# A change to a kernel

A Trainium2 kernel in Tile. Each change is traced through the code before it is run; then its result is given, and at the end why.

## The inputs

From the reference program:

~~~python
D_MODEL = 2048
BATCH = 1
SEQ = 256
DEPTH = 1
N_META = 16
N_HEADS = 8
N_KV_HEADS = 2
HEAD_DIM = 128
ATTN_WIDTH = N_HEADS * HEAD_DIM
KV_WIDTH = N_KV_HEADS * HEAD_DIM
N_IDX_HEADS = 16
IDX_DIM = 64
TOPK_MAX = 256
CONV_WIDTH = D_MODEL // 2
CONV_K = 3
D_FF = 5632
ROPE_THETA = 500000.0
ROT_DIV = 4
Q_BLOCK = 128
EPS = 1e-6
kernel_name = "hybrid_dsa_shortconv_macaron_block"
SPLITS = [ATTN_WIDTH, KV_WIDTH, KV_WIDTH, N_IDX_HEADS * IDX_DIM, IDX_DIM, N_IDX_HEADS,
          CONV_WIDTH, CONV_WIDTH, CONV_WIDTH, D_MODEL, D_MODEL]
IN_COLS = int(sum(SPLITS))
SPLIT_POINTS = [int(v) for v in np.cumsum(SPLITS)[:-1]]
_drawn_inputs = setup_inputs
def setup_inputs(seed: int = 0) -> dict:
    key = jax.random.key(seed)
    ks = jax.random.split(key, 20)
    f32 = jnp.float32
    def w(k, shape, fan_in):
        return jax.random.normal(k, shape, f32) * (fan_in ** -0.5)
    def gain(k, shape):
        return 1.0 + 0.02 * jax.random.normal(k, shape, f32)
    L = DEPTH
    return {
        "x": jax.random.normal(ks[0], (BATCH, SEQ, D_MODEL), f32),
        "meta_tokens": jax.random.normal(ks[1], (N_META, D_MODEL), f32),
        "ffn1_norm_g": gain(ks[2], (L, D_MODEL)),
        "ffn1_w_gate": w(ks[3], (L, D_MODEL, D_FF), D_MODEL),
        "ffn1_w_up": w(ks[4], (L, D_MODEL, D_FF), D_MODEL),
        "ffn1_w_down": w(ks[5], (L, D_FF, D_MODEL), D_FF),
        "mix_norm_g": gain(ks[6], (L, D_MODEL)),
        "w_in": w(ks[7], (L, D_MODEL, IN_COLS), D_MODEL),
        "q_norm_g": gain(ks[8], (L, HEAD_DIM)),
        "k_norm_g": gain(ks[9], (L, HEAD_DIM)),
        "conv_w": w(ks[10], (L, CONV_K, CONV_WIDTH), CONV_K),
        "conv_b": 0.01 * jax.random.normal(ks[11], (L, CONV_WIDTH), f32),
        "w_attn_branch": w(ks[12], (L, ATTN_WIDTH, D_MODEL), ATTN_WIDTH),
        "w_conv_branch": w(ks[13], (L, CONV_WIDTH, D_MODEL), CONV_WIDTH),
        "w_out": w(ks[14], (L, D_MODEL, D_MODEL), D_MODEL),
        "ffn2_norm_g": gain(ks[15], (L, D_MODEL)),
        "ffn2_w_gate": w(ks[16], (L, D_MODEL, D_FF), D_MODEL),
        "ffn2_w_up": w(ks[17], (L, D_MODEL, D_FF), D_MODEL),
        "ffn2_w_down": w(ks[18], (L, D_FF, D_MODEL), D_FF),
    }
def setup_inputs(seed=0):
    import zlib
    import numpy as np
    out = dict(_drawn_inputs(seed))
    spreads = {}
    factors = {'ffn1_norm_g': 4.243,
     'q_norm_g': 84.061,
     'k_norm_g': 27.85,
     'conv_b': 48.138,
     'ffn2_norm_g': 7.819}
    for name, (base, spread) in spreads.items():
        noise = np.random.default_rng([zlib.crc32(name.encode()), seed]).standard_normal(out[name].shape)
        drawn = base * np.exp(spread * noise) if base else spread * noise
        out[name] = __import__('jax').numpy.asarray(drawn.astype(out[name].dtype))
    for name, factor in factors.items():
        out[name] = (out[name] * factor).astype(out[name].dtype)
    return out
~~~

## The kernel

This version passes the check below. Parts that the changes do not touch are left out, as marked.

~~~python
from contextlib import ExitStack
import numpy as np
import concourse.bass as bass
import concourse.tile as tile
from concourse import mybir
from concourse._compat import with_exitstack
F32 = mybir.dt.float32
F32R = mybir.dt.float32r
AF = mybir.ActivationFunctionType
ALU = mybir.AluOpType
AX = mybir.AxisListType
P = 128
D = 2048
# ... lines 14 to 16 left out
FHALF = NF // 2
GROUPS = 6, 5
SEQ = 256
META = 16
T = META + SEQ
H = 8
G = 2
HD = 128
# ... lines 25 to 40 left out
BOTH = META + P + T
NKW = DI + HI
SMALL = 3 * KD + 3 * KC + KC + 2 * HD
ROPE = 2 * 16 + 2 * 8
MM_BUFS = 4
# ... lines 46 to 51 stand in the diff
LATER = LINE - META
# ... lines 53 to 75 stand in the diff
    def __init__(self, nc, raw_pool, split_pool):
        self.nc, self.raw_pool, self.split_pool = nc, raw_pool, split_pool
        self.loads, self.subs = [], []
        self.raw, self.ready = {}, {}
# ... lines 80 to 121 stand in the diff
            if between:
                between.pop(0)()
        self.raw[self.n_loaded] = raw
        self.n_loaded += 1
    def load(self, upto, between=(), queues=()):
        between, queues = list(between), list(queues)
# ... lines 128 to 136 stand in the diff
        while self.n_split < min(upto, len(self.subs)):
            view, kk, width, done = self.subs[self.n_split]
# ... lines 139 to 146 stand in the diff
                (hi[:, i * width : (i + 1) * width], lo[:, i * width : (i + 1) * width]) for i in range(kk)
            ]
            self.n_split += 1
            self.done.update(done)
# ... lines 151 to 169 stand in the diff
        self.first.append((max(self.at + lag - 1, least), fn))
    def run(self, queue, upto):
        due = sorted((w for w in queue if w[0] <= upto), key=lambda w: w[0])
        queue[:] = [w for w in queue if w[0] > upto]
        for _, fn in due:
            fn()
    def next(self):
        if not self.blocks:
# ... lines 178 to 184 stand in the diff
        return self.blocks.pop(0)
    def rest(self):
        out, self.blocks = self.blocks, []
        return out
    def flush(self):
        while self.first or self.waiting:
            at = min(w[0] for w in self.first + self.waiting)
            self.run(self.first, at)
            self.run(self.waiting, at)
# ... lines 194 to 216 left out
):
    nc = tc.nc
    const = ctx.enter_context(tc.tile_pool(name="const", bufs=1))
    raw_pool = ctx.enter_context(tc.tile_pool(name="rawp", bufs=RAW_BUFS))
    split_pool = ctx.enter_context(tc.tile_pool(name="splitp", bufs=SPLIT_BUFS))
# ... lines 222 to 224 left out
    st = Stream(nc, raw_pool, split_pool)
    def chunks(src, i0, i1, width=P):
        for i in range(i0, i1):
            st.add(src[i], RAW // width, width)
    st.add(wgu1[0], RAW // P, P, (4, 8, 12))
    st.add(wgu1[1], RAW // P, P, (4, 8))
# ... lines 231 to 234 left out
    st.add(wkw, KD, NKW)
# ... lines 236 to 240 left out
    chunks(wga, 0, KD * 3 // 2, 512)
    chunks(wo, 0, KD, 512)
    gu = down = 0
    made = []
    scratch = ctx.enter_context(tc.tile_pool(name="scratch", bufs=1, space=bass.MemoryType.DRAM))
# ... lines 246 to 259 stand in the diff
    h = first[:, KD:].rearrange("p (k t) -> p k t", t=T)
    ht = [
        first[:, KD + 4 * T * i :][:, :1024].rearrange("p (j c) -> p j c", j=2) for i in (3, 0, 1, 2)
    ]
    act = const.tile([P, KD, 2, PITCH], F32R, name="act")
    few = const.tile([P, 4, T], F32, name="few")
    ssq, R, R2 = [few[:, 0], few[:, 1]], few[:, 2], few[:, 3]
    rcol = const.tile([P, 3, 32], F32, name="rcol")
    sums = const.tile([P, 4, 2], F32, name="sums")
# ... lines 269 to 272 left out
    ones = const.tile([P, P], F32, name="ones")
    const.tile([P, 88], F32, name="fill")
    tmp.tile([P, 48], F32, name="fill", bufs=1)
    nc.gpsimd.memset(ones, 1.0)
# ... lines 277 to 311 left out
        nc.tensor.matmul(ps, whi, xhi, start=first, stop=False)
        nc.tensor.matmul(ps, whi, xlo, start=False, stop=False)
        nc.tensor.matmul(ps, wlo, xhi, start=False, stop=last)
    def fmajor(ps, xhi, xlo, n):
        for k in range(n):
            whi, wlo = st.next()
            mac(ps, whi, wlo, xhi(k), xlo(k), k == 0, k == n - 1)
    def pair(ps, whi, wlo, x, first, last):
        nc.tensor.matmul(ps.rearrange("p (a t) -> p a t", a=2), whi, x, start=first, stop=False)
        nc.tensor.matmul(ps[:, :SEQ], wlo, x[:, 0, :], start=False, stop=last)
    def paired(ps, x, n):
        for k in range(n):
            whi, wlo = st.next()
            pair(ps, whi, wlo, x(k), k == 0, k == n - 1)
    def tokens(ps_of, x, n):
        k = 0
        while k < n:
            blocks = [st.next()] + st.rest()
            for j, ps in ps_of.items():
                for i, (whi, wlo) in enumerate(blocks):
                    xhi, xlo = x(k + i, j, 0), x(k + i, j, 1)
                    nc.tensor.matmul(ps, xhi, whi, start=k + i == 0, stop=False)
                    nc.tensor.matmul(ps, xhi, wlo, start=False, stop=False)
                    nc.tensor.matmul(ps, xlo, whi, start=False, stop=k + i == n - 1)
            k += len(blocks)
    def trio(ps, x, w, first, last):
# ... lines 338 to 348 stand in the diff
                if tail and i == n - 1:
                    unit = [] if name == "0" else [
                        (c[j, q], of(k + u, j), 2 * u + 1 - q) for j in (1, 2) for q in range(2) for u in range(2)
                    ]
            else:
# ... lines 354 to 362 stand in the diff
        for unit, last in plan:
            blocks = blocks + [st.next()] + st.rest()
            for ps, xx, b in unit:
                trio(ps, xx, blocks[b], id(ps) not in flat[:at], id(ps) not in flat[at + 1 :])
                at += 1
            blocks = [] if unit else blocks
            if last:
                after_mixed()
    def act_tokens(k, j, part):
        t0, n = TT[j]
        return act[:, k, part, LATER + t0 : LATER + t0 + n]
    def joined(out, ps):
        u = tmp.tile([P, T], F32, name="u", tag="sq")[:, :SEQ]
        nc.scalar.activation(u, ps[:, SEQ:], AF.Copy)
        nc.vector.tensor_add(out, ps[:, :SEQ], u)
    def add_to(x, ps, scale, pairs):
        n = x.shape[1]
        nc.vector.scalar_tensor_tensor(x, ps[:, :n], scale, x, op0=ALU.mult, op1=ALU.add)
        if pairs:
            u = tmp.tile([P, T], F32, name="u", tag="sq")[:, :SEQ]
            nc.scalar.activation(u, ps[:, SEQ:], AF.Copy, scale=scale)
            nc.vector.tensor_add(x, x, u)
    def split_into(hi, lo, src):
        nc.scalar.activation(hi, src, AF.Copy)
        nc.vector.tensor_sub(lo, src, hi.bitcast(F32))
    def parts(at):
# ... lines 389 to 391 left out
    def next_act(d, gain, c0, at, by_vector=False):
        x = h[:, d, c0:]
        g = gain[:, d : d + 1]
        hi, lo = (f(d, c0) for f in parts(at))
# ... lines 396 to 399 left out
        nc.vector.scalar_tensor_tensor(lo, x, g, hi.bitcast(F32), op0=ALU.mult, op1=ALU.subtract)
    def square(d, c0):
        x = h[:, d, c0:]
        to = ssq[d % 2][:, c0:]
# ... lines 404 to 407 left out
    def rsqrt(dst, src, shape, scale, view=lambda x: x):
        n, m = shape
        v, y, z = (view(tmp.tile([P, T], F32, name=f"rs_{i}", bufs=1)[:n, :m]) for i in "vyz")
        def root():
            nc.vector.tensor_scalar(v, src, scale, EPS, op0=ALU.mult, op1=ALU.add)
            nc.scalar.activation(z, v, AF.Sqrt)
        def inverse():
            nc.vector.reciprocal(y, z)
            nc.vector.tensor_mul(z, y, y)
            nc.vector.tensor_mul(z, z, v)
            nc.vector.tensor_scalar(z, z, -0.5, 1.5, op0=ALU.mult, op1=ALU.add)
            nc.vector.tensor_mul(dst, y, z)
# ... lines 420 to 422 left out
    def norm(row, lag, cols=False):
        box = {}
        def two(x):
# ... lines 426 to 432 left out
        def inverse():
            box[0][1]()
            if cols:
                nc.vector.tensor_mul(R2, R, R)
                turned(rcol[:, 0], R[:, :32], 0, 0)
                for q in range(4):
                    turned(
                        rcol[:, 1:3], R[:, META:].rearrange("p (j r b) -> p r j b", r=4, b=32)[:, q], q, q
                    )
# ... lines 442 to 445 left out
    def start_tiles(two, n, xhi, xlo):
        four = [two[i // 2][:, i % 2, :] for i in range(4)]
        for k in range(KD):
            for ps in four:
                whi, wlo = st.next()
                mac(ps[:, :n], whi, wlo, xhi(k), xlo(k), k == 0, k == KD - 1)
        return four
    def ffn_features():
        n = T
        xhi, xlo = parts(LATER)
        with tc.tile_pool(name="ffn1", bufs=2, reuse_waits="tile") as fp:
            mid = fp.tile([P, FHALF, 2, PITCH], F32R, name="mid", bufs=1)
            i_hi, i_lo = (mid[:, :, i, PITCH - n :] for i in range(2))
            def gate(pg, box):
                box["t"] = fp.tile([P, n], F32, name="t")
                nc.vector.tensor_mul(box["t"], pg[:, :n], R)
            def silu(box):
                box["s"] = fp.tile([P, n], F32, name="s")
                nc.scalar.activation(box["s"], box["t"], AF.Silu)
            def times(pu, box):
# ... lines 466 to 476 stand in the diff
                        (b22, b22, b12, "sub"), (b12, b12, b11, "sub"), (b11, b22, b11, "add"), (b21, b21, b11, "sub")
                    )[n]
                    getattr(nc.vector, f"tensor_{op}")(to, a, b)
                st.later(load, at)
# ... lines 481 to 488 stand in the diff
            for c in range(2):
                for f in range(FHALF):
                    box = {}
                    side = int(c == 0 and f < 2)
                    if side:
                        if f == 0:
                            four = start_tiles(two, n, xhi, xlo)
# ... lines 496 to 500 left out
                    st.later(lambda box=box: silu(box), 2, least + 1)
                    if not side:
                        fmajor(pu[:, :n], xhi, xlo, KD)
                    st.later(lambda pu=pu, box=box: times(pu, box), 1 + side, least + 1)
                    st.later(lambda f=f, box=box: split_into(i_hi[:, f, :], i_lo[:, f, :], box["v"]), 2 + side, least + 1)
# ... lines 506 to 511 left out
    def turn_columns(mt, s, r):
        for q in range(4):
            turned(
                mt.rearrange("p f (j r b) -> p r j f b", j=2, r=4)[:, r],
# ... lines 516 to 527 stand in the diff
        of_quarter = hold.rearrange("(r f) q j c -> q f r (j c)", r=4)
        for q in range(4):
            nc.gpsimd.dma_start(x[q * 32 : q * 32 + 32], of_quarter[q])
    def turned_block(x, f):
        return x[:, :, :, f * 32 : f * 32 + 32].rearrange("p r j b -> p j r b")
    def ffn_tokens():
# ... lines 534 to 606 stand in the diff
                for _ in range(2):
                    one, two = mm_tile("one"), mm_tile("two")
                    sides.append((aux_tile("three"), one, two))
                x, one, two = sides[turns[0] % 2]
                c = {(1, 0): x[:, 0], (2, 0): x[:, 1], (1, 1): one, (2, 1): two}
# ... lines 612 to 614 left out
            def out_columns(d, j):
                queue = nc.gpsimd if st.n_loaded < len(st.loads) else (nc.sync, nc.scalar)[j - 1]
                queue.dma_start(out[j - 1, :, d * 512 : (d + 1) * 512], ht[d][:, j - 1])
            def half_to(to, x):
# ... lines 619 to 666 stand in the diff
        for d in ks[u]:
            next_act(d, gains[0], 0, LATER, d == 0)
    for u in range(len(ks)):
        if u <= AHEAD:
            features(u)
            st.split(u + 1)
        else:
            st.early(lambda u=u: features(u), u - AHEAD + 1)
    for d in range(KD):
        st.later(lambda d=d: square(d, 0), 5 + d * 7 // KD)
    ffn_features()
    late = {}
    with ExitStack() as mix:
        a_hi, a_lo = parts(LATER)
        mp = mix.enter_context(tc.tile_pool(name="mix", bufs=1, reuse_waits="tile"))
        mw = mix.enter_context(tc.tile_pool(name="mixw", bufs=2, reuse_waits="tile"))
        zz = [mp.tile([P, 1024], F32, name=f"zz{j}", tag=f"zz{j}") for j in range(2)]
        qiT = mp.tile([P, 8, SEQ], F32, name="qiT", tag="tA")
        qT = mp.tile([P, H, SEQ], F32, name="qT", tag="tB")
        ys = mp.tile([P, H, 2, SEQ], F32R, name="ys")
# ... lines 687 to 703 left out
        def rotation(z, j, rows, nh, half, at):
# ... lines 705 to 714 left out
            def sums():
# ... lines 716 to 731 left out
        def keep(i, ps, rows):
            if i % 3 == 0:
                zf[i // 3] = soft_tile("zf").rearrange("p a t -> p (a t)")[:, : 3 * T].rearrange("p (i t) -> p i t", i=3)
            to = zf[i // 3][:rows, i % 3, :]
# ... lines 736 to 757 left out
        def few_turn():
            for q in range(4):
                n = 3 if q < DI // 32 else 2
                to = zk[0].rearrange("p (i c b) -> p c i b", c=4, b=32)[:, q, :n]
                turned(to, zf[0][:, :n, :32], 0, q)
                to = vt[2].rearrange("p (i c b) -> p c i b", c=4, b=32)[:, q]
# ... lines 764 to 778 left out
        def h_norm(m):
            root, inverse = rsqrt(hrr[:, :m], hss[:, :m], (P, m), 1.0 / HD)
# ... lines 781 to 818 left out
        def turn(dst, j):
            px = aux_tile("pqt")
            for c in range(8):
                nc.tensor.transpose(
                    px[:, c // 4, c % 4 * P : (c % 4 + 1) * P], zz[j - 1][:, c * P : (c + 1) * P], ident
                )
            st.later(
                lambda: nc.scalar.activation(
                    dst[:, :, (j - 1) * P : j * P], px.rearrange("p a (c t) -> p (a c) t", t=P), AF.Copy
                )
            )
# ... lines 830 to 840 left out
        def index(p, lag):
            px = aux_tile("pidx")
            for j in (1, 2):
                for a in range(2):
                    nc.tensor.matmul(
                        px[:, a, SIDE[j]],
                        qiT[a * DI : (a + 1) * DI, p, (j - 1) * P : j * P],
                        kall[a * DI : (a + 1) * DI, G, META : META + SEEN[j]],
                        start=True,
                        stop=True,
                    )
            def after():
                r = soft_tile("relu")
                nc.scalar.activation(r, pair_of(px), AF.Relu)
                for a in range(2):
                    hh = 2 * p + a
                    for j in (1, 2):
                        x = acc[:, SIDE[j]]
                        nc.vector.scalar_tensor_tensor(
                            x, r[:, a, SIDE[j]], zk[j][:, 2 * HD + DI + hh : 2 * HD + DI + hh + 1],
                            cbias[:, SIDE[j]] if hh == 0 else x, op0=ALU.mult, op1=ALU.add,
                        )
            st.later(after, lag)
# ... lines 864 to 933 left out
        def values(p0):
            px = aux_tile("ppv")
            for i in range(2):
# ... lines 937 to 944 left out
                to = ys[:, 2 * p : 2 * p + 2]
# ... lines 946 to 999 left out
        def conv_b(c, pb, y):
# ... lines 1001 to 1003 left out
            to = cs[c // 4][:, c % 4]
# ... lines 1005 to 1030 left out
        def attn_merge(g, pbr, sg):
# ... lines 1032 to 1034 left out
            mt = mp.tile([P, 4, SEQ], F32, name="mt", tag="keys")
# ... lines 1036 to 1051 left out
        def turn_h(g, r, q):
            src = h[:, 4 * g : 4 * g + 4, META:].rearrange("p f (j r b) -> p r j f b", j=2, r=4)[:, r]
            dst = (ht[g] if g else spare).rearrange("p j (f q b) -> p q j f b", f=4, q=4)[:, q]
            turned(dst, src, r, q)
        for g in range(4):
            for r in range(4):
                for q in (0, 2):
                    steps.append(lambda g=g, r=r, q=q: (turn_h(g, r, q), turn_h(g, r, q + 1)))
        steps.append(lambda: nc.scalar.activation(ht[0], spare, AF.Copy))
        for branch, merge in ((conv_out, conv_merge), (attn_out, attn_merge)):
            for g in range(4):
                box = {}
                pgt = {j: mm_tile(f"pgt{j}") for j in (1, 2)}
                tokens(pgt, act_tokens, KD)
                st.later(lambda pgt=pgt, box=box: box.update(s=gate(pgt)))
# ... lines 1067 to 1069 left out
        def add_out(g, po, box):
            for j in (1, 2):
                nc.vector.tensor_add(ht[g][:, j - 1], po[j], ht[g][:, j - 1])
            for j in (1, 2):
                junk = late["junk"]()
                nc.scalar.activation(junk, ht[g][:, j - 1], AF.Square, accum_out=sums[:, g, j - 1 : j])
        late["junk"] = lambda: mp.tile([P, 512], F32, name="junk", tag="vts")
# ... lines 1077 to 1084 stand in the diff
                    act[:, d, i, LATER + META :][:, :SEQ].rearrange("p (j r b) -> p j r b", j=2, r=4) for i in range(2)
                )
                gain = gains[2][:, d : d + 1]
                nc.scalar.activation(hi, turned_block(x, f), AF.Copy, scale=gain)
                for j in range(2):
                    nc.vector.scalar_tensor_tensor(
                        lo[:, j], turned_block(x, f)[:, j], gain, hi[:, j].bitcast(F32), op0=ALU.mult, op1=ALU.subtract
                    )
        for g in range(4):
# ... lines 1094 to 1103 stand in the diff
    "wo", "wgu2", "wd2",
]
def _tiles(w, n):
    k, cols = w.shape[0] // P, w.shape[1] // n
    return np.ascontiguousarray(w.reshape(k, P, cols, n).transpose(2, 1, 0, 3)).reshape(cols, P, k * n)
def _chunks(tiles):
    flat = np.ascontiguousarray(tiles.transpose(1, 0, 2)).reshape(P, -1, RAW)
# ... lines 1111 to 1118 left out
def _quads(a, b):
    k = a.shape[1] // 512
    a, b = (x.reshape(P, k // 2, 2, 512).transpose(1, 0, 2, 3) for x in (a, b))
    return np.stack([b[:, :, 0], a[:, :, 0], b[:, :, 1], a[:, :, 1]], 2).reshape(-1, P, RAW)
def _down_quads(w):
    cut = GROUPS[0] * 512
    parts = [_tiles(x, 512) for x in (w[:cut], w[cut:])]
# ... lines 1126 to 1172 left out
    at = np.concatenate([[0], np.cumsum(widths)])
# ... lines 1174 to 1184 left out
def kernel(**inputs):
# ... lines 1186 to 1190 left out
    for name in _INS:
        x = np.ascontiguousarray(laid[name])
        arrays[f"in_{name}_dram"] = x
        args.append(nc.dram_tensor(f"in_{name}_dram", x.shape, mybir.dt.from_np(x.dtype), kind="ExternalInput").ap())
    args.append(nc.dram_tensor("out_0_dram", (SEQ // P, P, D), F32, kind="ExternalOutput").ap())
# ... lines 1196 to 1200 left out
~~~

## The check

Each version is built for the chip and then run in the instruction-level simulator with its race detector on. The run must end, and the outputs must be finite and agree with the reference within bounds. A version can fail by a data race, a semaphore race, a deadlock, NaN or inf, wrong values, a read of memory that it has not written, or a refusal by the build. The simulator fills memory that was never written with NaN and refuses most reads of bytes that still belong to an earlier tile. Tile gives a tile its slot at its first write; tiles of one tag take their slots in the order in which the code first writes them, while other ready work may be reordered; a deadlock over slots is found when the kernel is built.

## Change 1, to the kernel above

~~~diff
--- before.py
+++ after.py
@@ -46,6 +46,7 @@
 RAW_BUFS = 3
 SPLIT_BUFS = 4
 AHEAD = 3
+MORE = 1
 WARM = 4, 4, 1
 LINE = 64
 PITCH = 5 * LINE
@@ -53,23 +54,23 @@
 SUB = 1024
 HALF = 512
 MIXED = 1, 3, 5
-FIRST_MIXED = 5,
-MADE = MIXED
-JOBS_FROM, JOBS_EVERY = 24, 7
+FIRST_MIXED = 3,
+JOBS_FROM, JOBS_EVERY = 24, 5
 DOWN_MIXED = {6: (5, 7, 9), 5: (5, 7)}
 RAW = 2048
-def order(n, mixed, made=()):
+LAG = dict(
+    spread=(0, 0, 0, 1, 1), gather=(0, 0, 0), silu=(1, 1), times=(2, 2), turn=(4, 4), move=12, hi=(27, 27),
+    lo=(28, 28), combos=(29, 29, 32, 32, 33, 33, 36, 36, 36), last_times=(4, 6), last_turn=(8, 11, 14, 14),
+    last_split=16, half=(1, 5), drain=(1, 3, 3), act_combos=(4, 7, 26), factors=(23, 25, 27), out=(1, 2, 4, 17),
+    act_split=(6, 15, 31),
+)
+def order(n, mixed):
     out, i = [], 0
     while i < n:
         if i not in mixed:
             out += [(i, "0"), (i, "1")]
         else:
-            a, b, c, d = [(i, x) for x in ("ABCD" if i in made else "abcd")]
-            if i + 1 in mixed or i + 1 == n:
-                out += [a, b, c, d]
-            else:
-                i += 1
-                out += [a, (i, "0"), b, c, (i, "1"), d]
+            out += [(i, x) for x in "ABCD"]
         i += 1
     return out
 class Stream:
@@ -80,42 +81,28 @@
         self.n_loaded = self.n_split = self.at = 0
         self.blocks, self.waiting, self.steps = [], [], []
         self.first = []
-        self.ring, self.n_ring, self.kept, self.done = [], 0, 0, set()
+        self.kept, self.done = 0, set()
+        self.more, self.turn, self.ahead = [], 0, AHEAD
     def add(self, src, n, width, cuts=()):
         per = min(SUB // width, SUB // P)
         g = len(self.loads)
-        self.loads.append((src, n * width, cuts, 2))
+        self.loads.append((src, n * width, cuts))
         at = [0, *cuts, n] if cuts else [*range(0, n, per), n]
         for a, b in zip(at, at[1:]):
             view = lambda a=a, b=b: self.raw[g][:, a * width : b * width]
             self.subs.append((view, b - a, width, (g,) if b == n else ()))
     def add_part(self, name, src, made=None):
         def load(x):
-            self.loads.append((x, x.shape[1], (), 1))
+            self.loads.append((x, x.shape[1], ()))
             return len(self.loads) - 1
-        if name in "01ABCD":
-            g = load({
-                "0": lambda: src[:, :SUB], "1": lambda: src[:, SUB:], "A": lambda: src[:, HALF : 3 * HALF],
-                "B": lambda: src[:, 3 * HALF :], "C": lambda: made[:, :SUB], "D": lambda: made[:, SUB:],
-            }[name]())
-            n = self.loads[g][1]
-            self.subs.append((lambda: self.raw[g][:, :n], n // HALF, HALF, (g,)))
-        else:
-            if name == "a":
-                self.pair = load(src[:, :SUB]), load(src[:, SUB:])
-            one, two = self.pair
-            view = lambda: self.part(self.raw[one], self.raw[two], name)
-            self.subs.append((view, 1 if name == "d" else 2, HALF, self.pair if name == "b" else ()))
+        if name in "0A":
+            self.own = load(src if name == "0" else src[:, HALF:]), name == "A" and load(made)
+        g = self.own[name in "CD"]
+        a, b = {"0": (0, 2), "1": (2, 4), "A": (0, 2), "B": (2, 3), "C": (0, 2), "D": (2, 4)}[name]
+        self.subs.append((lambda: self.raw[g][:, a * HALF : b * HALF], b - a, HALF, (g,) if name in "1BD" else ()))
     def load_one(self, between=(), queues=()):
-        src, n, cuts, slots = self.loads[self.n_loaded]
-        if slots == 1:
-            tile, half = divmod(self.n_ring, 2)
-            if tile < RAW_BUFS and not half:
-                self.ring.append(self.raw_pool.tile([P, RAW], F32, name="raw"))
-            raw = self.ring[tile % RAW_BUFS][:, half * SUB : half * SUB + SUB]
-            self.n_ring += 1
-        else:
-            raw = self.raw_pool.tile([P, RAW], F32, name="raw")
+        src, n, cuts = self.loads[self.n_loaded]
+        raw = self.raw_pool.tile([P, RAW], F32, name="raw")
         at = [0, *(c * P for c in cuts), n]
         for a, b in zip(at, at[1:]):
             (queues.pop(0) if queues else self.nc.sync).dma_start(raw[:, a:b], src[:, a:b])
@@ -128,9 +115,7 @@
         while self.n_loaded < upto:
             self.load_one(between, queues)
     def fill(self):
-        while self.n_loaded < len(self.loads) and (
-            sum(x[3] for x in self.loads[self.kept : self.n_loaded + 1]) <= 2 * RAW_BUFS
-        ):
+        while self.n_loaded < min(len(self.loads), self.kept + RAW_BUFS):
             self.load_one()
     def split(self, upto):
         nc = self.nc
@@ -139,8 +124,7 @@
             self.fill()
             raw = view()
             n = kk * width
-            hi = self.split_pool.tile([P, SUB], F32R, name="whi")
-            lo = self.split_pool.tile([P, SUB], F32R, name="wlo")
+            hi, lo = self.place()
             nc.scalar.activation(hi[:, :n], raw, AF.Copy)
             nc.vector.tensor_sub(lo[:, :n], raw, hi[:, :n].bitcast(F32))
             self.ready[self.n_split] = [
@@ -151,19 +135,14 @@
             while self.kept in self.done:
                 self.kept += 1
             self.fill()
-    def part(self, one, two, name):
-        sub, add = self.nc.vector.tensor_sub, self.nc.vector.tensor_add
-        b12, b11, b22, b21 = (x[:, i * HALF : (i + 1) * HALF] for x in (one, two) for i in range(2))
-        t3, t2, t4 = (self.mix[:, i * HALF : (i + 1) * HALF] for i in range(3))
-        if name == "a":
-            sub(t3, b22, b12)
-            sub(b12, b12, b11)
-            return two
-        if name == "b":
-            add(t2, t3, b11)
-            sub(t4, b21, t2)
-            return one
-        return self.mix[:, : 2 * HALF] if name == "c" else t4
+    def place(self):
+        if self.more:
+            self.turn = (self.turn + 1) % (SPLIT_BUFS + len(self.more))
+            if self.turn < len(self.more):
+                return self.more[self.turn]
+        return [self.split_pool.tile([P, SUB], F32R, name=n) for n in ("whi", "wlo")]
+    def put(self, fn, slot):
+        (self.waiting if slot % 2 else self.first).append((self.at + slot // 2, fn))
     def later(self, fn, lag=1, least=0):
         self.waiting.append((max(self.at + lag - 1, least), fn))
     def early(self, fn, lag=1, least=0):
@@ -178,7 +157,7 @@
             self.run(self.first, self.at)
             if self.steps:
                 self.steps.pop(0)()
-            self.split(self.at + 1 + AHEAD)
+            self.split(self.at + 1 + self.ahead)
             self.run(self.waiting, self.at)
             self.blocks = self.ready.pop(self.at)
             self.at += 1
@@ -246,14 +225,16 @@
     for n in GROUPS:
         for f in range(n):
             now = MIXED if gu else FIRST_MIXED
-            sums = {i: scratch.tile([P, RAW], F32, name=f"made{gu + i}") for i in now if i in MADE}
-            made += [(gu + i, x) for i, x in sums.items()]
-            for i, name in order(8, now, MADE):
+            sums = {i: scratch.tile([P, RAW], F32, name=f"made{gu + i}") for i in now}
+            made += [(wgu2[gu + i], x) for i, x in sums.items()]
+            for i, name in order(8, now):
                 st.add_part(name, wgu2[gu + i], sums.get(i))
             gu += 8
         for _ in range(2):
+            sums = {i: scratch.tile([P, RAW], F32, name=f"sums{down + i}") for i in DOWN_MIXED[n]}
+            made += [(wd2[down + i], x) for i, x in sums.items()]
             for i, name in order(2 * n, DOWN_MIXED[n]):
-                st.add_part(name, wd2[down + i])
+                st.add_part(name, wd2[down + i], sums.get(i))
             down += 2 * n
     const.tile([P, 16], F32, name="lead")
     first = const.tile([P, KD + KD * T], F32, name="first")
@@ -338,11 +319,11 @@
         nc.tensor.matmul(ps, x(0), w[0], start=first, stop=False)
         nc.tensor.matmul(ps, x(0), w[1], start=False, stop=False)
         nc.tensor.matmul(ps, x(1), w[0], start=False, stop=last)
-    def quads(c, m, x, mixed, n, after_mixed, tail=False, made=()):
+    def quads(c, m, x, mixed, n, after_mixed, tail=False):
         def of(k, j):
             return lambda part: x(k, j, part)
         plan, joined = [], []
-        for i, name in order(n, mixed, made):
+        for i, name in order(n, mixed):
             k = 2 * i
             if name in "01":
                 unit = [(c[j, q], of(k + int(name), j), 1 - q) for j in (1, 2) for q in (1, 0)]
@@ -354,9 +335,9 @@
                 s1, s2, s3, s4 = (lambda part, q=q, i=i: mixed[i](q, part) for q in range(4))
                 p1, p2, p3, p4 = (m[1], of(k, 1)), (c[1, 0], of(k + 1, 1)), (c[1, 1], s4), (c[2, 0], of(k + 1, 2))
                 p5, p6, p7 = (m[5], s1), (m[6], s2), (m[7], s3)
-                unit = dict(a=(p3, p2), b=(p5, p1), c=(p7, p6), d=(p4,), A=(p1, p3), B=(p2,), C=(p5, p6), D=(p7, p4))
+                unit = dict(A=(p1, p3), B=(p2,), C=(p5, p6), D=(p7, p4))
                 unit = [(*p, b) for b, p in enumerate(unit[name])]
-            plan.append((unit, i == max(mixed) and name in "dD"))
+            plan.append((unit, i == max(mixed) and name == "D"))
         flat = [id(p[0]) for unit, _ in plan for p in unit]
         at = 0
         blocks = []
@@ -466,11 +447,13 @@
                 box["v"] = fp.tile([P, n], F32, name="v")
                 nc.vector.tensor_mul(box["v"], pu[:, :n], R)
                 nc.vector.tensor_mul(box["v"], box["v"], box["s"])
-            def job(i, to, at):
+            def job(src, to, at):
                 box = {}
                 def load():
                     box["x"] = fp.tile([P, RAW], F32, name="made", bufs=3)
-                    nc.gpsimd.dma_start(box["x"], wgu2[i])
+                    if at < JOBS_FROM + 3 * JOBS_EVERY:
+                        nc.vector.tensor_copy(box["x"][:, :1], ones[:, :1])
+                    nc.gpsimd.dma_start(box["x"], src)
                 def sums(n):
                     b12, b11, b22, b21 = (box["x"][:, i * HALF : (i + 1) * HALF] for i in range(4))
                     to, a, b, op = (
@@ -481,8 +464,8 @@
                 for n in range(4):
                     st.later(lambda n=n: sums(n), at + JOBS_EVERY + n)
                 st.later(lambda: nc.gpsimd.dma_start(to, box["x"]), at + JOBS_EVERY + 4)
-            for at, (i, to) in enumerate(made):
-                job(i, to, JOBS_FROM + at * JOBS_EVERY)
+            for i, (src, to) in enumerate(made):
+                job(src, to, JOBS_FROM + i * JOBS_EVERY)
             two = [aux_tile(f"start{i}") for i in range(2)]
             norm(two[0][:, :, T : T + T // 2], 13)
             least = st.at + 14
@@ -516,12 +499,11 @@
                 s.rearrange("p j (f q b) -> p q j f b", f=4, q=4)[:, q],
                 q, r,
             )
-    def turn_blocks(x, s):
-        for j in range(2):
-            nc.vector.transpose(
-                x[:, :, j].rearrange("p q (f b) -> p f q b", f=4),
-                s[:, j].rearrange("p (f q b) -> p f q b", q=4, f=4),
-            )
+    def turn_block(x, s, j):
+        nc.vector.transpose(
+            x[:, :, j].rearrange("p q (f b) -> p f q b", f=4),
+            s[:, j].rearrange("p (f q b) -> p f q b", q=4, f=4),
+        )
     def move_blocks(x):
         hold = scratch.tile([P, 4, 2, P], F32, name="hold", bufs=2)
         nc.gpsimd.dma_start(hold, x)
@@ -534,73 +516,119 @@
         with ExitStack() as pools:
             fp = pools.enter_context(tc.tile_pool(name="ffn2", bufs=1, reuse_waits="tile"))
             mid = fp.tile([P, 4 * GROUPS[0], 2, SEQ], F32R, name="mid")
-            st.mix = fp.tile([P, 3 * HALF], F32, name="mix")
             u = fp.tile([P, 4, 512], F32, name="u")
             comb = fp.tile([P, len(MIXED), 3, 2, P], F32R, name="comb")
+            written = set()
+            def known(key, x):
+                assert key in written, key
+                return x
             mixed = {
-                i: lambda q, part, n=n, i=i: comb[:, n, q - 1, part] if q else halves[:, 2 * i, part, 1]
+                i: lambda q, part, n=n, i=i: known(i, comb[:, n, q - 1, part] if q else halves[:, 2 * i, part, 1])
                 for n, i in enumerate(MIXED)
             }
             late["junk"] = lambda: u[:, 0]
+            st.more = [[fp.tile([P, SUB], F32R, name=f"{n}{i}") for n in ("whi", "wlo")] for i in range(MORE)]
+            st.ahead = AHEAD + MORE
             below = fp.tile([P, 3, 3, 2, P], F32R, name="below")
             halves = act[:, :, :, LATER + META :].rearrange("p k i (j t) -> p k i j t", j=2)
             middle = mid.rearrange("p k i (j t) -> p k i j t", j=2)
-            def combos(x, i, parts):
-                y = st.mix[:, :HALF].rearrange("p (b j t) -> p b j t", b=2, j=2)
-                z = st.mix[:, HALF : 2 * HALF].rearrange("p (q t) -> p q t", q=4)
+            def pool_of_sums():
+                return few.rearrange("p a t -> p (a t)")[:, :1024]
+            def halves_of(hi, lo, x):
+                return (
+                    lambda: nc.scalar.activation(hi, x, AF.Copy),
+                    lambda: nc.vector.tensor_sub(lo, x, hi.bitcast(F32)),
+                )
+            def put(fns, slots):
+                for fn, slot in zip(fns, slots, strict=True):
+                    st.put(fn, slot)
+            def combos(x, i, parts, key):
+                y = pool_of_sums()[:, :HALF].rearrange("p (b j t) -> p b j t", b=2, j=2)
+                z = pool_of_sums()[:, HALF : 2 * HALF].rearrange("p (q t) -> p q t", q=4)
                 x = x[:, 2 * i : 2 * i + 2].bitcast(F32)
-                nc.vector.tensor_add(y, x[:, :, 0], x[:, :, 1])
-                nc.vector.tensor_add(z[:, 0], y[:, 0, 1], y[:, 1, 1])
-                nc.vector.tensor_sub(z[:, 1], z[:, 0], y[:, 0, 0])
-                nc.vector.tensor_sub(z[:, 2], y[:, 0, 0], y[:, 0, 1])
-                nc.vector.tensor_sub(z[:, 3], y[:, 1, 0], z[:, 1])
+                sub, add = nc.vector.tensor_sub, nc.vector.tensor_add
+                out = [
+                    lambda: add(y, x[:, :, 0], x[:, :, 1]),
+                    lambda: add(z[:, 0], y[:, 0, 1], y[:, 1, 1]),
+                    lambda: sub(z[:, 1], z[:, 0], y[:, 0, 0]),
+                    lambda: sub(z[:, 2], y[:, 0, 0], y[:, 0, 1]),
+                    lambda: sub(z[:, 3], y[:, 1, 0], z[:, 1]),
+                ]
                 q = 0
                 for part in parts:
                     n = part.shape[1]
-                    split_into(part[:, :, 0], part[:, :, 1], z[:, q : q + n])
+                    out += halves_of(part[:, :, 0], part[:, :, 1], z[:, q : q + n])
                     q += n
+                out[-1] = lambda last=out[-1]: (last(), written.add(key))
+                return out
             def act_combos(i):
-                combos(halves, i, [halves[:, 2 * i : 2 * i + 1, :, 1], comb[:, MIXED.index(i)]])
-            def down_combos(n, i):
-                combos(middle, i, [middle[:, 2 * i : 2 * i + 1, :, 1], below[:, n]])
-            def down_sum(n, i):
-                return lambda q, part: below[:, n, q - 1, part] if q else middle[:, 2 * i, part, 1]
+                return combos(halves, i, [halves[:, 2 * i : 2 * i + 1, :, 1], comb[:, MIXED.index(i)]], i)
+            def down_combos(n, i, key):
+                return combos(middle, i, [middle[:, 2 * i : 2 * i + 1, :, 1], below[:, n]], key)
+            def down_sum(n, i, key):
+                return lambda q, part: known(key, below[:, n, q - 1, part] if q else middle[:, 2 * i, part, 1])
             late["x"] = lambda: fp.tile([P, 4, 2, P], F32, name="mt")
+            late["done"] = lambda g: written.add(("act", g))
+            written.update(("act", g) for g in late["early"])
             root, inverse = rsqrt(rcol[:, 0, :2], sums[:, 0], (P, 2), 1.0 / D)
             def add_up():
                 for g in (0, 2):
                     nc.vector.tensor_add(sums[:, g], sums[:, g], sums[:, g + 1])
                 nc.vector.tensor_add(sums[:, 0], sums[:, 0], sums[:, 2])
-            st.later(add_up, 3)
-            st.later(root, 4)
-            st.later(inverse, 5)
+            put((add_up, root, lambda: (inverse(), written.add("rcol"))), LAG["factors"])
             def spread(m):
-                nc.scalar.activation(u[:, 0], m[1], AF.Copy)
-                nc.vector.tensor_add(u[:, 2], m[6], u[:, 0])
-                nc.vector.tensor_add(u[:, 1], m[7], u[:, 2])
-                nc.vector.tensor_add(u[:, 2], m[5], u[:, 2])
-                nc.vector.tensor_add(u[:, 3], m[5], u[:, 1])
-            def gather(x, c, box):
-                s = box["s"] = few.rearrange("p a t -> p (a t)")[:, :1024].rearrange("p (j c) -> p j c", j=2)
-                nc.vector.tensor_add(s, x, u[:, :2])
-                for j in (1, 2):
-                    nc.vector.tensor_add(u[:, j + 1], c[j, 1], u[:, j + 1])
-                for j in (1, 2):
-                    nc.scalar.activation(s[:, j - 1], s[:, j - 1], AF.Silu, scale=rcol[:, 0, j - 1 : j])
-            def times(box):
-                s = box["s"]
-                for j in (1, 2):
-                    nc.vector.scalar_tensor_tensor(
+                add = nc.vector.tensor_add
+                return (
+                    lambda: nc.scalar.activation(u[:, 0], m[1], AF.Copy),
+                    lambda: add(u[:, 2], m[6], u[:, 0]),
+                    lambda: add(u[:, 1], m[7], u[:, 2]),
+                    lambda: add(u[:, 2], m[5], u[:, 2]),
+                    lambda: add(u[:, 3], m[5], u[:, 1]),
+                )
+            def gate_of():
+                return pool_of_sums().rearrange("p (j c) -> p j c", j=2)
+            def gather(x, c):
+                s = gate_of()
+                add = nc.vector.tensor_add
+                return (
+                    lambda: add(s, x, u[:, :2]),
+                    lambda: add(u[:, 2], c[1, 1], u[:, 2]),
+                    lambda: add(u[:, 3], c[2, 1], u[:, 3]),
+                )
+            def silu():
+                s = gate_of()
+                return [
+                    lambda j=j: nc.scalar.activation(s[:, j - 1], s[:, j - 1], AF.Silu, scale=known("rcol", rcol[:, 0, j - 1 : j]))
+                    for j in (1, 2)
+                ]
+            def times():
+                s = gate_of()
+                return [
+                    lambda j=j: nc.vector.scalar_tensor_tensor(
                         s[:, j - 1], u[:, j + 1], rcol[:, 0, j - 1 : j], s[:, j - 1], op0=ALU.mult, op1=ALU.mult
                     )
+                    for j in (1, 2)
+                ]
             def turn_gated(box):
-                box["x"] = fp.tile([P, 4, 2, P], F32, name="mt")
-                turn_blocks(box["x"], box["s"])
-            def split_blocks(to, mt):
+                s = gate_of()
+                def one(j):
+                    if j == 0:
+                        box["x"] = fp.tile([P, 4, 2, P], F32, name="mt")
+                    turn_block(box["x"], s, j)
+                return [lambda j=j: one(j) for j in range(2)]
+            def split_blocks(to, box):
+                out = []
                 for j in range(2):
-                    x = mt[:, :, j].rearrange("p r (f b) -> p f r b", f=4)
+                    x = lambda j=j: box["x"][:, :, j].rearrange("p r (f b) -> p f r b", f=4)
                     hi, lo = (to[:, :, i, j * P : (j + 1) * P].rearrange("p f (r b) -> p f r b", r=4) for i in range(2))
-                    split_into(hi, lo, x)
+                    out += [
+                        lambda x=x, hi=hi: nc.scalar.activation(hi, x(), AF.Copy),
+                        lambda x=x, hi=hi, lo=lo: nc.vector.tensor_sub(lo, x(), hi.bitcast(F32)),
+                    ]
+                return out[::2], out[1::2]
+            def split_last(to, m, f, g):
+                split_into(to[:, :, 0], to[:, :, 1], m)
+                written.update({("mid", g, f, 0), ("mid", g, f, 1)})
             turns = [0]
             def banks():
                 sides = []
@@ -619,48 +647,56 @@
                 nc.vector.scalar_tensor_tensor(to, x, 0.5, to, op0=ALU.mult, op1=ALU.add)
             def gather_down(d, x, c, last):
                 if not last:
-                    half_to(ht[d], x)
-                for j in (1, 2):
-                    for q in (0, 1) if last else (1,):
-                        half_to(ht[d + q][:, j - 1], c[j, q])
-                        if last:
-                            out_columns(d + q, j)
+                    return [lambda: half_to(ht[d], x)] + [
+                        lambda j=j: half_to(ht[d + 1][:, j - 1], c[j, 1]) for j in (1, 2)
+                    ]
+                def one(j, q):
+                    half_to(ht[d + q][:, j - 1], c[j, q])
+                    out_columns(d + q, j)
+                return [lambda j=j, q=q: one(j, q) for j in (1, 2) for q in (0, 1)]
             for g, n in enumerate(GROUPS):
                 for f in range(n):
                     box = {}
                     x, c, m = banks()
                     if f == g == 0:
                         rest = [i for i in MIXED if i not in FIRST_MIXED]
-                        for i, lag in zip((*FIRST_MIXED, *rest), (6, 16, 17)):
-                            st.later(lambda i=i: act_combos(i), lag)
+                        for i, *slots in zip((*FIRST_MIXED, *rest), LAG["act_combos"], LAG["act_split"]):
+                            put(act_combos(i), 5 * (slots[0],) + 4 * (slots[1],))
                     now = {i: mixed[i] for i in (MIXED if f or g else FIRST_MIXED)}
-                    quads(c, m, act_tokens, now, 8, lambda m=m: st.early(lambda: spread(m)), made=MADE)
-                    st.early(lambda x=x, c=c, box=box: gather(x, c, box))
+                    quads(c, m, lambda k, j, part: known(("act", k // 4), act_tokens(k, j, part)), now, 8, lambda m=m: put(spread(m), LAG["spread"]))
+                    put(gather(x, c), LAG["gather"])
+                    put(silu(), LAG["silu"])
                     to = mid[:, 4 * f : 4 * f + 4]
                     if f < n - 1:
-                        st.later(lambda box=box: times(box), 3)
-                        st.later(lambda box=box: turn_gated(box), 5)
-                        st.later(lambda box=box: move_blocks(box["x"]), 6)
-                        st.later(lambda to=to, box=box: split_blocks(to, box["x"]), 14)
-                        for q, i in enumerate(i for i in DOWN_MIXED[n] if i // 2 == f):
-                            st.later(lambda i=i, n=n: down_combos(DOWN_MIXED[n].index(i), i), 18 + q)
+                        put(times(), LAG["times"])
+                        put(turn_gated(box), LAG["turn"])
+                        st.put(lambda box=box: move_blocks(box["x"]), LAG["move"])
+                        his, los = split_blocks(to, box)
+                        for j in range(2):
+                            st.put(his[j], LAG["hi"][j])
+                            st.put(lambda lo=los[j], f=f, g=g, j=j: (lo(), written.add(("mid", g, f, j))), LAG["lo"][j])
+                        for i in DOWN_MIXED[n]:
+                            if i // 2 == f:
+                                st.put(lambda g=g, f=f: [known(("mid", g, f, j), 0) for j in range(2)], LAG["combos"][0])
+                                put(down_combos(DOWN_MIXED[n].index(i), i, (g, i)), LAG["combos"])
                     else:
-                        st.later(lambda box=box: times(box), 2)
-                        st.later(lambda box=box: box.update(m=fp.tile([P, 4, SEQ], F32, name="mt")), 3)
-                        for r in range(4):
-                            st.later(lambda box=box, r=r: turn_columns(box["m"], box["s"], r), 3 + r // 2)
-                        st.later(lambda to=to, box=box: split_into(to[:, :, 0], to[:, :, 1], box["m"]), 5)
-                def middle_tokens(k, j, part):
-                    return mid[:, k, part, (j - 1) * P : j * P]
+                        put(times(), LAG["last_times"])
+                        def turn(r, box=box):
+                            if r == 0:
+                                box["m"] = fp.tile([P, 4, SEQ], F32, name="mt")
+                            turn_columns(box["m"], gate_of(), r)
+                        put([lambda r=r: turn(r) for r in range(4)], LAG["last_turn"])
+                        st.put(lambda to=to, box=box, f=f, g=g: split_last(to, box["m"], f, g), LAG["last_split"])
+                def middle_tokens(k, j, part, g=g):
+                    return known(("mid", g, k // 4, j - 1), mid[:, k, part, (j - 1) * P : j * P])
                 for d in (0, 2):
                     x, c, m = banks()
-                    now = {i: down_sum(q, i) for q, i in enumerate(DOWN_MIXED[n])}
+                    now = {i: down_sum(q, i, (g, i)) for q, i in enumerate(DOWN_MIXED[n])}
                     def after(m=m, d=d):
-                        st.early(lambda: spread(m))
-                        st.later(lambda: half_to(ht[d], u[:, :2]))
-                        st.later(lambda: half_to(ht[d + 1], u[:, 2:]), 2)
+                        put(spread(m), LAG["spread"])
+                        put([lambda q=q: half_to(ht[d + q], u[:, 2 * q : 2 * q + 2]) for q in range(2)], LAG["half"])
                     quads(c, m, middle_tokens, now, 2 * n, after, g and d)
-                    st.early(lambda d=d, x=x, c=c, g=g: gather_down(d, x, c, g == 1))
+                    put(gather_down(d, x, c, g == 1), LAG["drain"] if not g else 4 * (0,))
             st.flush()
     ks = [(k,) for k in range(6)] + [(k, k + 1) for k in range(6, KD, 2)]
     def features(u):
@@ -1077,8 +1113,12 @@
         late["x"] = lambda: mp.tile([P, 4, 2, P], F32, name="mx", tag="keys")
         def turn_out(g, box):
             box["x"] = late["x"]()
-            turn_blocks(box["x"], ht[g])
+            for j in range(2):
+                turn_block(box["x"], ht[g], j)
+        late["early"] = set()
+        late["done"] = late["early"].add
         def to_act(g, x):
+            late["done"](g)
             for f in range(4):
                 d = 4 * g + f
                 hi, lo = (
@@ -1094,10 +1134,10 @@
             box = {}
             po = {j: mm_tile(f"po{j}") for j in (1, 2)}
             tokens(po, lambda k, j, part: ms[k][:, part, (j - 1) * P : j * P], KD)
-            st.later(lambda g=g, po=po, box=box: add_out(g, po, box))
-            st.later(lambda g=g, box=box: turn_out(g, box), 2)
-            st.later(lambda box=box: move_blocks(box["x"]), 3)
-            st.later(lambda g=g, box=box: to_act(g, box["x"]), 8)
+            st.put(lambda g=g, po=po, box=box: add_out(g, po, box), LAG["out"][0])
+            st.put(lambda g=g, box=box: turn_out(g, box), LAG["out"][1])
+            st.put(lambda box=box: move_blocks(box["x"]), LAG["out"][2])
+            st.put(lambda g=g, box=box: to_act(g, box["x"]), LAG["out"][3])
     ffn_tokens()
 _INS = [
     "h", "small", "rope", "cbias", "ident", "wgu1", "wd1", "wk", "wkw", "wv", "wqi", "wq", "wcv", "wgc", "wga",
~~~

### Trace

Step 1. Hunks in order.
- Constants: MORE=1, FIRST_MIXED=(3,), JOBS_EVERY=5, a LAG table, and `order` emitting only ABCD for mixed indices.
- Stream: the half-slot ring is removed, every load gets its own `raw` tile (3 slots), `add_part` is rewritten, and `place`, `put` and `ahead` are new.
- Inputs: down weights also get DRAM `sums` tiles.
- `quads`: upper-case units only.
- `job`: takes its source, and the first three jobs write one column of `made` by VectorE first.
- `turn_block`: one j per call.
- ffn_tokens: `st.mix` is gone, combos work in `few`, there is one extra whi/wlo pair, and the work is cut into slots, with some of its reads guarded by `known`.
- Output stage: `to_act` moves to slot 17 and records `late["done"]`.

Step 2. Do the new loads carry the right blocks? "A" loads `src[:, HALF:]` (1536 columns), then `made`. A is raw[0:1024] = old src[512:1536], B is raw[1024:1536] = old src[1536:], and C and D are the halves of `made`. These are the old upper-case views. `(g,) if name in "1BD"` frees each load at its last part. With kept = g at A, `kept + RAW_BUFS` admits g, g+1 and g+2, so C finds g+1 loaded. Slot reuse needs kept to have passed the older tile. This closes.

Step 3. Do down weights keep their meaning with ABCD? The job turns [b12,b11,b22,b21] into [b12-b11, t2, b22-b12, b21-t2]. C pairs (p5,p6) and D pairs (p7,p4). Old lower-case p5 used b12-b11, p6 t2, p7 t3 and p4 t4: the same. `_down_quads` lies partly in left-out lines, but its passing lower-case use had the same block order. `order` feeds both the stream and `quads`, so their sequences agree.

Step 4. Jobs. Count: 1+10*3+2*3+2*2 = 41. The last load is at 24+200=224 and its store at 233; formerly 31 jobs ended at 245. Job i stores at +9, and job i+3 loads at +15, so three slots suffice. The one-column copy is an ordinary VectorE SBUF write, which the DMA then overwrites under a tracked dependency.

Step 5. Split slots. Let S be `at` on entering ffn_tokens. Before it, subs up to S+2 are split. `next` at S now splits S+3 and S+4. `turn` goes 1,2, so both come from the pool; S+3 takes S-1's slot, while S+4 takes the slot of sub S, whose matmuls are written only afterwards. Deadlock? Those matmuls need sub S (already split), act group 0 and PSUM, none of which needs S+4. Those matmuls are on TensorE, whose queue the blocked write does not hold, so it resolves. The same holds for S+5 and S+6; S+7 uses `more`, and from S+8 each split replaces a consumed sub. The final tail, which holds back one sub, has no later splits.

Step 6. First gate tile (18 subs, i=3 mixed at subs 6 to 9).
- combos(3): sums at S+2, splits at S+3, used at S+6.
- combos(1): sums at S+3 in the waiting queue, after combos(3)'s splits in the first queue; splits at S+7 waiting, after unmixed subs 2 and 3.
- combos(5): sums at S+13, splits at S+15. This overwrites k=10, j=2, whose unmixed read is at sub 12, already written.
`few` next becomes the gate at S+18. rcol is complete at S+13 waiting, before silu at S+18 waiting. The `put` lengths of combos, spread, gather, silu and times under strict zip are 9, 5, 3, 2, 2, all matching.

Step 7. Middle tile, base B after its quads, 22 subs to the next. times B+1, turn B+2, move B+6, hi B+13 waiting, lo B+14 first, down combos B+14 waiting to B+18, next gather B+22. `few` and `mt` are free in time. Equal-step entries keep insertion order because the sort is stable. z parts: hi of part 0 at B+16 waiting follows the reads of x at B+14.

Step 8. Last tile of a group: times B+2 and B+3, turns B+4 to B+7, split B+8. The down product reads it at sub 26 (n=12) or 20 (n=10). The combos for i=9 ended at B-4, before gather at B. `known` therefore finds its keys. `below` for group 1 is rewritten only after group 0's down reads.

Step 9. Down results: `spread` then `half` at +0 waiting and +2 waiting; after D, 4 subs remain in each case, so both run before `gather_down`. The last one stores each `ht` piece after its last addition.

Step 10. `to_act`. Each out group is 8 subs. Group 2 registers at S-8 and slot 17 gives S, waiting; formerly lag 8 gave S-1. `ffn_tokens()` stands outside the mix `ExitStack`, so group 2's `box["x"]`, a tile of `mp`, is now read after `mp` was closed. Whose bytes are they then? Before the waiting run at S, ffn_tokens writes nothing in `fp`: the two splits at S use `splitp`, `more` is first written at S+7's split, junk `u` comes later in the same waiting run, the new `mt` at S+1, and `comb` at S+3. A tile's release depends on all of its accessors, and `fp` tiles gain their space at first write, so this read precedes every possible overwrite. Whether the builder itself rejects an access after a pool closes is not shown.

Step 11. Are act groups present? Group 2 is needed at S+10 and written at S; group 3 is needed at S+14 and written at S+8. Group 3's tile comes from `fp` through `late["x"]`. `late["early"]` covers groups 0 and 1, and `late["done"]` the rest.

Step 12. Space. The ffn2 pool loses 6144 bytes and gains 8192, net 2048, totalling 88064, against ffn1's 87424. The full total cannot be formed, as const and tmp parts are left out.

Step 13. Weighing. No order, index or value fault was found. The riskiest new access is group 2's read of a closed pool's tile at S. It is covered by the fact that no `fp` tile is written before it and that a release depends on all accessors. If it fails, it does so as a stale read or a build refusal; the 2048 extra bytes are a smaller risk. The forecast is a pass.

Verdict before the run: it passes the check (chance of passing: 66 in 100).

### Result

The version passed the check. It also gave the right result on a Trainium2 chip.

## Why change 1 passed

A near version read memory that it had not written, or went out of bounds:

~~~text
RuntimeError: Attempt to read data for sbuf tensor comb_14211 (id: 1609) accessed memory that's potentially conflicting with
  - keys_8860 (line 715, id: 905)
~~~

From that version to this one (the hunks that bear on the fault; 14 others are left out):

~~~diff
--- before.py
+++ after.py
@@ -54,15 +55,13 @@
 HALF = 512
 MIXED = 1, 3, 5
-FIRST_MIXED = 3, 5
-TURNS = ()
+FIRST_MIXED = 3,
 JOBS_FROM, JOBS_EVERY = 24, 5
 DOWN_MIXED = {6: (5, 7, 9), 5: (5, 7)}
 RAW = 2048
 LAG = dict(
-    spread=(0, 0, 0, 0, 0), gather=(0, 0, 0), silu=(0, 0), times=(5, 5), turn=(9, 9), move=11, hi=(27, 27), lo=(27, 27),
-    combos=(35, 35, 35, 35, 35, 35, 35, 35, 35),
-    last_times=(3, 3), last_turn=(5, 5, 7, 7), last_split=9,
-    half=(1, 3), drain=(0, 0, 0),
-    act_combos=(11, 31, 33), factors=(5, 7, 9), out=(1, 3, 5, 15),
+    spread=(0, 0, 0, 1, 1), gather=(0, 0, 0), silu=(1, 1), times=(2, 2), turn=(4, 4), move=12, hi=(27, 27),
+    lo=(28, 28), combos=(29, 29, 32, 32, 33, 33, 36, 36, 36), last_times=(4, 6), last_turn=(8, 11, 14, 14),
+    last_split=16, half=(1, 5), drain=(1, 3, 3), act_combos=(4, 7, 26), factors=(23, 25, 27), out=(1, 2, 4, 17),
+    act_split=(6, 15, 31),
 )
 def order(n, mixed):
@@ -520,9 +519,15 @@
             u = fp.tile([P, 4, 512], F32, name="u")
             comb = fp.tile([P, len(MIXED), 3, 2, P], F32R, name="comb")
+            written = set()
+            def known(key, x):
+                assert key in written, key
+                return x
             mixed = {
-                i: lambda q, part, n=n, i=i: comb[:, n, q - 1, part] if q else halves[:, 2 * i, part, 1]
+                i: lambda q, part, n=n, i=i: known(i, comb[:, n, q - 1, part] if q else halves[:, 2 * i, part, 1])
                 for n, i in enumerate(MIXED)
             }
             late["junk"] = lambda: u[:, 0]
+            st.more = [[fp.tile([P, SUB], F32R, name=f"{n}{i}") for n in ("whi", "wlo")] for i in range(MORE)]
+            st.ahead = AHEAD + MORE
             below = fp.tile([P, 3, 3, 2, P], F32R, name="below")
             halves = act[:, :, :, LATER + META :].rearrange("p k i (j t) -> p k i j t", j=2)
@@ -555,12 +560,15 @@
                     out += halves_of(part[:, :, 0], part[:, :, 1], z[:, q : q + n])
                     q += n
+                out[-1] = lambda last=out[-1]: (last(), written.add(key))
                 return out
             def act_combos(i):
-                return combos(halves, i, [halves[:, 2 * i : 2 * i + 1, :, 1], comb[:, MIXED.index(i)]])
-            def down_combos(n, i):
-                return combos(middle, i, [middle[:, 2 * i : 2 * i + 1, :, 1], below[:, n]])
-            def down_sum(n, i):
-                return lambda q, part: below[:, n, q - 1, part] if q else middle[:, 2 * i, part, 1]
+                return combos(halves, i, [halves[:, 2 * i : 2 * i + 1, :, 1], comb[:, MIXED.index(i)]], i)
+            def down_combos(n, i, key):
+                return combos(middle, i, [middle[:, 2 * i : 2 * i + 1, :, 1], below[:, n]], key)
+            def down_sum(n, i, key):
+                return lambda q, part: known(key, below[:, n, q - 1, part] if q else middle[:, 2 * i, part, 1])
             late["x"] = lambda: fp.tile([P, 4, 2, P], F32, name="mt")
+            late["done"] = lambda g: written.add(("act", g))
+            written.update(("act", g) for g in late["early"])
             root, inverse = rsqrt(rcol[:, 0, :2], sums[:, 0], (P, 2), 1.0 / D)
             def add_up():
@@ -650,8 +661,8 @@
                     if f == g == 0:
                         rest = [i for i in MIXED if i not in FIRST_MIXED]
-                        for i, slot in zip((*FIRST_MIXED, *rest), LAG["act_combos"]):
-                            put(act_combos(i), 9 * (slot,))
+                        for i, *slots in zip((*FIRST_MIXED, *rest), LAG["act_combos"], LAG["act_split"]):
+                            put(act_combos(i), 5 * (slots[0],) + 4 * (slots[1],))
                     now = {i: mixed[i] for i in (MIXED if f or g else FIRST_MIXED)}
-                    quads(c, m, act_tokens, now, 8, lambda m=m: put(spread(m), LAG["spread"]))
+                    quads(c, m, lambda k, j, part: known(("act", k // 4), act_tokens(k, j, part)), now, 8, lambda m=m: put(spread(m), LAG["spread"]))
                     put(gather(x, c), LAG["gather"])
                     put(silu(), LAG["silu"])
~~~

The easiest break is a mixed product that reads its combination before it is traced. With `FIRST_MIXED = 3,` only pair 3 is mixed in the first gate tile. Its A unit, at sub 6, reads `s4` from `comb`. Its sums have slot 4 (S+2) and its splits slot 6 (S+3). Pair 5 runs unmixed at subs 12 and 13, and its splits (slot 31, S+15 waiting) come after those reads and before the next tile, which starts at S+18 and reads pair 5's combination first at S+32.

The near version had `FIRST_MIXED = 3, 5` and `act_combos=(11, 31, 33)`. Pair 5's A unit was then sub 12. Its `p3` reads `comb[:, 2, 2, part]`, but slot 31 wrote it only in the waiting run at S+15. The read stood first in the code, so no dependency could hold it, and the bytes still belonged to the earlier `keys` tile. The message names `comb` and `keys`. That the reader is pair 5 is inferred, but pair 3 (S+5 waiting, read at S+6) and pair 1 (S+16 waiting, read at S+22) were in time.

`known(i, ...)` now asserts at build time that the key was traced first. Rule, from the code and the message: in straight code, tracked dependencies never make a read wait for a write that comes later in the code.

The trace in hindsight. The forecast was right. Step 6 decided it: pair 3 is written at S+3 and used at S+6, and pair 5 is split at S+15 after unmixed reads at 12 and 13. Recounting gives the same 41 jobs, last store at 233, 18 and 22 subs, and 88064 against 87424 bytes.

Step 13 named the closed pool as the riskiest access; the near version's failure lay in the `comb` timing of step 6. Step 5 rested on the matmuls on TensorE passing a blocked write, step 10 on the builder accepting a tile of a closed pool, step 12 on a partial total, and step 3 partly on left-out `_down_quads`. The result settles these for this build: no deadlock, no refusal, no stale read, right values.

To carry over. When deferred work is moved between numbered slots, or an index joins a "mixed" set, compute for the first tile the sub at which each combination is written and the sub at which its first unit reads it, counting which operand that first unit uses. The write must come earlier in the code, since tracked dependencies cannot make a read wait for a later write.
